# A change to a kernel

A Trainium2 kernel in raw Bass. Each change is traced through the code before it is run; then its result is given, and at the end why.

## The inputs

From the reference program:

~~~python
D_MODEL = 1024
BATCH = 1
SEQ = 512
DEPTH = 2
DEC_BATCH = 8
DEC_SEQ = 1
PAST_LEN = 4096
PAGE_SIZE = 128
N_AB = (DEPTH + 1) // 2
N_C = DEPTH // 2
EPS = 1e-6
D_A = D_MODEL // 2
CONV_W = 31
H_B = 4
D_BV = D_MODEL // 2
D_BK = D_BV // 2
DK_B = D_BK // H_B
DV_B = D_BV // H_B
GATE_RANK = 16
GATE_TAU = 16.0
GLA_CHUNK = 64
D_IN_AB = 2 * D_A + 2 * D_BK + 2 * D_BV + GATE_RANK
H_C = 16
D_NOPE = 64
D_ROPE = 32
D_V = 64
R_Q = 384
R_KV = 256
D_IN_C = R_Q + R_KV + D_ROPE
ROPE_BASE = 10000.0
MLA_SCALE = (D_NOPE + D_ROPE) ** -0.5
Q_BLOCK = 128
H_P = 8
N_KEYS = 128
N_EXPERTS = N_KEYS * N_KEYS
D_KEY = 256
D_HALF = D_KEY // 2
TOPK = 16
PEER_BLOCK = 128
kernel_name = 'hybrid_conv_gla_mla_peer_step'
~~~

The reference program's inputs, by name, type and shape:

~~~text
x_prompt: float32 [1, 512, 1024]
x_sample: float32 [8, 1, 1024]
cache_ckv: float32 [1, 320, 128, 256]
cache_kpe: float32 [1, 320, 128, 32]
state_conv: float32 [1, 8, 30, 512]
state_gla: float32 [1, 8, 4, 64, 128]
page_table: int32 [8, 32]
ab_norm: float32 [1, 1024]
ab_w_in: float32 [1, 1024, 2576]
conv_w: float32 [1, 31, 512]
conv_b: float32 [1, 512]
conv_ln_g: float32 [1, 512]
conv_ln_b: float32 [1, 512]
gla_w_gate: float32 [1, 16, 256]
gla_b_gate: float32 [1, 256]
gla_head_g: float32 [1, 128]
ab_w_out: float32 [1, 1024, 1024]
c_norm: float32 [1, 1024]
c_w_in: float32 [1, 1024, 672]
c_q_norm: float32 [1, 384]
c_kv_norm: float32 [1, 256]
c_w_q_b: float32 [1, 384, 1536]
c_w_uk: float32 [1, 256, 16, 64]
c_w_uv: float32 [1, 256, 16, 64]
c_w_out: float32 [1, 1024, 1024]
ffn_norm: float32 [2, 1024]
peer_w_q: float32 [2, 1024, 2048]
peer_keys: float32 [2, 8, 2, 128, 128]
peer_u: float32 [2, 16384, 1024]
peer_v: float32 [2, 16384, 1024]
final_norm: float32 [1024]
~~~

## The kernel

This version passes the check below. Parts that the changes do not touch are left out, as marked.

~~~python
from contextlib import ExitStack
import numpy as np
import concourse.bass as bass
from concourse import mybir
F32 = mybir.dt.float32
I32 = mybir.dt.int32
U32 = mybir.dt.uint32
ALU = mybir.AluOpType
ACT = mybir.ActivationFunctionType
AX = mybir.AxisListType
D_MODEL, SEQ, DEC_BATCH, PAST_LEN, PAGE = 1024, 512, 8, 4096, 128
EPS = 1e-6
D_A, CONV_W, H_B, D_BV, D_BK, DK_B, DV_B, GATE_RANK = 512, 31, 4, 512, 256, 64, 128, 16
GATE_TAU = 16.0
D_IN_AB = 2 * D_A + 2 * D_BK + 2 * D_BV + GATE_RANK
H_C, D_NOPE, D_ROPE, D_V, R_Q, R_KV = 16, 64, 32, 64, 384, 256
D_IN_C = R_Q + R_KV + D_ROPE
ROPE_BASE = 10000.0
MLA_SCALE = (D_NOPE + D_ROPE) ** -0.5
H_P, N_KEYS, D_KEY, D_HALF, TOPK = 8, 128, 256, 128, 16
N_EXPERTS = N_KEYS * N_KEYS
KC = D_MODEL // 128
TOK = SEQ + DEC_BATCH
NT = SEQ // 128
# ... lines 25 to 39 left out
    def sem(name):
        made.append(nc.alloc_semaphore(prefix + name))
        return made[-1]
# ... lines 43 to 56 left out
def even_layer(nc, w, out, ident, x_sb):
    with ExitStack() as ctx:
        def sb(name, shape, dt=F32):
            return ctx.enter_context(nc.sbuf_tensor("a_" + name, shape, dt))
        sem = signals(nc, ctx, "a_")
        arena = sb("arena", [128, KC * D_IN_AB])
        w_in = arena[:, :].rearrange("p (k n) -> p k n", k=KC)
        w_out = arena[:, 0:KC * D_MODEL].rearrange("p (k n) -> p k n", k=KC)
        cursor = [KC * D_MODEL]
        def carve(*dims):
            n = int(np.prod(dims))
# ... lines 68 to 90 left out
        own_seq = sb("own_seq", [DEC_BATCH, DEC_BATCH])
# ... lines 92 to 94 left out
        xs = scratch[:, 0:2 * D_MODEL].rearrange("p (b n) -> p b n", b=2)
# ... lines 96 to 124 left out
        def pair(t, rows=128):
            return t[0:rows, :].rearrange("p (b n) -> p b n", b=2)[:, :, 0:half]
        def halves(ap):
            return ap.rearrange("p (b n) -> p b n", b=2)
        def by_head(t, c, h):
            at = 512 * (h % 2) + 256 * (c % 2) + 128 * (h // 2)
            return ps[t][:, at:at + 128]
# ... lines 132 to 161 left out
        def _(sp):
            for (lo, hi), arrived in zip(W_IN_COLS, w_in_in):
                for k in range(KC):
                    sp.dma_start(w_in[:, k, lo:hi], w["ab_w_in"][0, 128 * k:128 * k + 128, lo:hi]).then_inc(arrived, 16)
            sp.dma_start(masks[:], w["level_masks"]).then_inc(masks_in, 16)
            sp.wait_ge(row_ps, NT + 1)
            sp.dma_start(w_out, w["ab_w_out"][0].rearrange("(k p) n -> p k n", p=128)).then_inc(w_out_in, 16)
# ... lines 169 to 171 left out
            sp.dma_start(out["new_conv_sample"][0, :, 0:PAD - 1, :], w["state_conv"][0, :, 1:PAD, :]).then_inc(stores, 16)
# ... lines 173 to 200 left out
        def _(act):
            act.dma_start(norm_col[:], w["ab_norm_cols"]).then_inc(small_in, 16)
            act.dma_start(conv_wc[:], w["conv_w_cols"]).then_inc(small_in, 16)
            act.dma_start(chan[:], w["chan_cols"]).then_inc(small_in, 16)
            act.dma_start(w_gate[:], w["gla_w_gate"][0]).then_inc(small_in, 16)
            act.dma_start(gate_b[:], w["gate_b_cols"]).then_inc(small_in, 16)
            act.dma_start(head_gain[:], w["gla_head_g"].to_broadcast([128, DV_B])).then_inc(small_in, 16)
            act.dma_start(own_seq[:], w["own_seq"]).then_inc(small_in, 16)
            act.dma_start(st_conv[:], w["state_conv_cols"]).then_inc(state_in, 16)
# ... lines 210 to 212 left out
            def channel_out(j):
# ... lines 214 to 219 left out
                elif j in (K0, K1):
                    ins = nc.scalar.copy(halves(kT[:, j - K0, :]), pair(src))
                elif j in (Q0, Q1):
# ... lines 223 to 264 left out
            for g in range(2):
                act.dma_start(s_smp[:, g], w["state_gla"][0, :, 2 * g:2 * g + 2].rearrange("b h k v -> (h k) b v")).then_inc(state_in, 16)
# ... lines 267 to 297 left out
        def _(dve):
# ... lines 299 to 304 left out
            for t in range(NT + 1):
                n = rows_of(t)
                nc.vector.tensor_tensor_reduce(u[0:n, 2 * (t % 2):2 * (t % 2) + 2, PAD:PAD + 512], x_sb[0:n, t, :].rearrange("p (a b) -> p a b", a=2),
                                               x_sb[0:n, t, :].rearrange("p (a b) -> p a b", a=2), 1.0 / D_MODEL, 0.0,
# ... lines 309 to 414 left out
            for c in range(NT):
# ... lines 416 to 418 left out
                for g in range(2):
                    for h in range(2):
                        rows = slice(64 * h, 64 * h + 64)
                        src = kv_bank(c)[rows, 256 * g + 128 * h:256 * g + 128 * h + 128]
                        if c == 0:
                            last = nc.vector.tensor_copy(state[rows, 1, g, :], src)
                        else:
                            last = nc.vector.scalar_tensor_tensor(out=state[rows, c + 1, g, :], in0=state[rows, c, g, :], scalar=bend[rows, g, c:c + 1],
# ... lines 427 to 447 left out
            def v_block(h):
                if h >= 2:
                    dve.wait_ge(skv_ps, h - 1)
                nc.vector.tensor_tensor(vblk[:, h % 2], bc(v[0:DEC_BATCH, NT, DV_B * h:DV_B * h + DV_B].unsqueeze(1), [DEC_BATCH, DEC_BATCH, DV_B]),
                                        bc(own_seq[:].unsqueeze(2), [DEC_BATCH, DEC_BATCH, DV_B]), ALU.mult).then_inc(vblk_ready, 1)
            v_block(0)
            v_block(1)
            for h in range(H_B):
                rows = slice(64 * (h % 2), 64 * (h % 2) + 64)
                dve.wait_ge(skv_ps, h + 1)
                dve.wait_ge(s_decayed, 2)
                nc.vector.tensor_tensor(s_smp[rows, h // 2], s_smp[rows, h // 2], ps[0][rows, :].rearrange("p (b v) -> p b v", b=DEC_BATCH), ALU.add).then_inc(skv_used, 1)
                if h + 2 < H_B:
                    v_block(h + 2)
            for h in range(H_B):
                dve.wait_ge(so_ps, h + 1)
                step(nc.vector.tensor_tensor(vblk[:, 0], ps[3][0:DEC_BATCH, :].rearrange("p (b v) -> p b v", b=DEC_BATCH),
                                             bc(own_seq[:].unsqueeze(2), [DEC_BATCH, DEC_BATCH, DV_B]), ALU.mult))
# ... lines 466 to 473 left out
        def _(pe):
            for t in range(NT + 1):
# ... lines 476 to 479 left out
                for k in range(KC):
                    last = nc.tensor.transpose(ps[2 + t % 2][:, 128 * k:128 * k + n], xs[0:n, t % 2, 128 * k:128 * k + 128], ident[0:n, 0:n])
                last.then_inc(xT_ps, 1)
            pe.wait_ge(xT_ready, NT + 1)
            def channel_job(j):
# ... lines 485 to 489 left out
                rows = GATE_RANK if j == GLOW else 128
                if j in (L0, L1):
                    pe.wait_ge(job_act, evacuated(GLOW)[1])
                for b in range(2):
                    dst = ps[j % 2][0:rows, 512 * b:512 * b + half]
# ... lines 495 to 497 left out
                    for k in range(KC):
                        last = nc.tensor.matmul(dst, w_in[:, k, JOB_COLS[j]:JOB_COLS[j] + rows], xT[:, k, half * b:half * b + half],
# ... lines 500 to 535 left out
            def last_rows():
                pe.wait_ge(xc_ready, 1)
                for c in range(4):
                    nc.tensor.transpose(ps[2][0:PAD, 128 * c:128 * c + 128], u[:, c, SEQ:SEQ + PAD], ident[:])
                    last = nc.tensor.transpose(ps[2][0:DEC_BATCH, 512 + 128 * c:512 + 128 * c + 128], u[:, c, PAD + SEQ:PAD + TOK], ident[:])
                last.then_inc(tail_ps, 1)
            for l in range(LEVELS + 1):
# ... lines 543 to 548 left out
                for cp in range(2):
# ... lines 550 to 552 left out
                    for c in (2 * cp, 2 * cp + 1):
                        for h in range(H_B):
                            rows = slice(64 * (h % 2), 64 * (h % 2) + 64)
                            last = nc.tensor.matmul(by_head(i % 2, c, h), k_[rows, h // 2, 128 * c:128 * c + 128],
                                                    q_[rows, h // 2, 128 * c:128 * c + 128], start=True, stop=True)
# ... lines 558 to 565 left out
            for c in range(NT):
                for g in range(2):
                    last = nc.tensor.transpose(ps[2][:, 256 * c + 128 * g:256 * c + 128 * g + 128], kD[:, g, 128 * c:128 * c + 128], ident[:])
            last.then_inc(kdt_ps, 1)
            pe.wait_ge(kdt_ready, 1)
            for g in range(2):
                last = nc.tensor.transpose(ps[2][0:DEC_BATCH, 128 * g:128 * g + 128], kT[:, g, SEQ:TOK], ident[:])
# ... lines 573 to 578 left out
            def b_transposed(t):
# ... lines 580 to 585 left out
                for c in range(4):
                    last = nc.tensor.transpose(ps[2][:, n * c:n * c + n], b_rows[0:n, t % 2, 128 * c:128 * c + 128], ident[0:n, 0:n])
                last.then_inc(bT_ps, 1)
            for t in range(NT):
# ... lines 590 to 593 left out
                for h in range(H_B):
                    rows = slice(64 * (h % 2), 64 * (h % 2) + 64)
                    dst = by_head(1 + 2 * (t % 2), 0, h)
                    last = nc.tensor.matmul(dst, attn[:, t // 2, h % 2, t % 2, 128 * (h // 2):128 * (h // 2) + 128], v[:, t, 128 * h:128 * h + 128], start=True, stop=(t == 0))
                    if t:
                        last = nc.tensor.matmul(dst, qB[rows, h // 2, 128 * t:128 * t + 128], state[rows, t, h // 2, :], start=False, stop=True)
# ... lines 600 to 605 left out
            for h in range(H_B):
                rows = slice(64 * (h % 2), 64 * (h % 2) + 64)
# ... lines 608 to 610 left out
                for b in range(2):
                    last = nc.tensor.matmul(ps[0][rows, 512 * b:512 * b + 512], k_rows[:, 64 * h:64 * h + 64],
# ... lines 613 to 615 left out
            for h in range(H_B):
                rows = slice(64 * (h % 2), 64 * (h % 2) + 64)
                if h:
                    pe.wait_ge(so_used, h)
                for b in range(2):
                    last = nc.tensor.matmul(ps[3][0:DEC_BATCH, 512 * b:512 * b + 512], qT[rows, h // 2, SEQ:TOK],
                                            s_smp[rows, h // 2, 4 * b:4 * b + 4, :].rearrange("p b v -> p (b v)"), start=True, stop=True)
# ... lines 623 to 636 left out
RING = 8
GROUP = 2
GROUPS = TOPK // GROUP
NEG = -3.0e38
def peer_layer(nc, w, layer, ident, x_sb):
    with ExitStack() as ctx:
        def sb(name, shape, dt=F32):
            return ctx.enter_context(nc.sbuf_tensor(f"p{layer}_{name}", shape, dt))
        def psum(name, shape):
            return ctx.enter_context(nc.psum_tensor(f"p{layer}_{name}", shape, F32))
        sem = signals(nc, ctx, f"p{layer}_")
        rows = sb("rows", [128, RING, 2 * D_MODEL])
        w_q = sb("w_q", [128, KC, H_P * D_KEY])
        keysT = sb("keysT", [128, 2 * H_P * N_KEYS])
        gain = sb("gain", [128, D_MODEL])
        zero = sb("zero", [128, 128])
        eps = sb("eps", [128, 1])
        iota16 = sb("iota16", [128, TOPK])
        spread = sb("spread", [DEC_BATCH, 128])
        gatherT = sb("gatherT", [128, DEC_BATCH])
        own_k = sb("own_k", [128, TOPK])
        x_cur = sb("x_cur", [128, D_MODEL])
        x_next = sb("x_next", [128, D_MODEL])
        xT = sb("xT", [128, KC, 128])
        xT_first = sb("xT_first", [128, KC, 128])
        sq = sb("sq", [128, D_MODEL])
# ... lines 663 to 687 left out
        ids_lo = sb("ids_lo", [128, TOPK // 2], U32)
        ids_hi = sb("ids_hi", [128, TOPK // 2], U32)
        gate = sb("gate", [128, TOPK])
        dots = sb("dots", [128, 4, GROUP])
        acts = sb("acts", [128, 4, GROUP])
        diag = sb("diag", [128, 4, GROUP, 128])
        acc = psum("acc", [128, D_MODEL])
        turn = psum("turn", [128, D_MODEL])
        q_bank = psum("q_bank", [128, 512])
        s_bank = psum("s_bank", [128, 512])
        loaded, w_q_first, w_q_in, zeroed = sem("loaded"), sem("w_q_first"), sem("w_q_in"), sem("zeroed")
        sq_ready, root_ready, xn_ready, xT_ps, xT_ready, xcur_ready = (sem("sq_ready"), sem("root_ready"), sem("xn_ready"), sem("xT_ps"), sem("xT_ready"), sem("xcur_ready"))
        q_ps, q_ready, s_ps, s_ready, routed, rel_ready, ex_ready = (sem("q_ps"), sem("q_ready"), sem("s_ps"), sem("s_ready"), sem("routed"), sem("rel_ready"), sem("ex_ready"))
        qT_ps, qT_ready, looked = sem("qT_ps"), sem("qT_ready"), sem("looked")
        rt, inv_ready, gates_ready, gate_copied = sem("rt"), sem("inv_ready"), sem("gates_ready"), sem("gate_copied")
# ... lines 703 to 712 stand in the diff
            sp.dma_start(gain[:], w["ffn_norm"][layer:layer + 1, :].to_broadcast([128, D_MODEL])).then_inc(loaded, 16)
            sp.dma_start(iota16[:], w["iota16"]).then_inc(loaded, 16)
            sp.dma_start(spread[:], w["spread"]).then_inc(loaded, 16)
            sp.dma_start(gatherT[:], w["gatherT"]).then_inc(loaded, 16)
            sp.dma_start(own_k[:], w["own_k"]).then_inc(loaded, 16)
            sp.dma_start(keysT[:], w["keysT"][layer]).then_inc(loaded, 16)
            for heads, arrived in (((0, 1), w_q_first), ((1, H_P), w_q_in)):
                cols = slice(D_KEY * heads[0], D_KEY * heads[1])
                for k in range(KC):
                    sp.dma_start(w_q[:, k, cols], w["peer_w_q"][layer, 128 * k:128 * k + 128, cols]).then_inc(arrived, 16)
        @block.gpsimd
# ... lines 724 to 754 stand in the diff
                n = rows_of(t) if isinstance(t, int) else 128
                if not first:
                    act.wait_ge(xn_ready, t)
                    act.sem_inc(paced_act, 1)
                nc.scalar.activation(sq[0:n, :], x_sb[0:n, t, :] if isinstance(t, int) else x_sb[:, bass.ds(t, 1), :].rearrange("p a n -> p (a n)"),
                                     ACT.Square, scale=D_MODEL ** -0.5, accum_out=rstd[0:n, :]).then_inc(sq_ready, 1)
                act.wait_ge(sq_ready, t + 1)
                nc.scalar.activation(rstd[0:n, :], rstd[0:n, :], ACT.Sqrt, bias=eps[0:n, :]).then_inc(root_ready, 1)
# ... lines 763 to 778 left out
            def gelu(i, g):
                act.wait_ge(dotted, i + 1)
                nc.scalar.activation(acts[:, g % 4, :], dots[:, g % 4, :], ACT.Gelu).then_inc(gelud, 1)
            def first_window(h):
                a, b = 2 * h + 1, 2 * h + 2
                i = h * GROUPS
# ... lines 785 to 795 left out
                for g in range(5, GROUPS):
                    gelu(i + g, g)
                exps(b, 128)
            def window(t, h, n, opens=False):
                m = (t + 1) * H_P + h
                i = (t * H_P + h) * GROUPS
# ... lines 802 to 813 left out
                for g in range(3, GROUPS - 1):
                    gelu(i + g, g)
                exps(m, n)
                gelu(i + GROUPS - 1, GROUPS - 1)
# ... lines 818 to 836 left out
            for g in range(H_P // GROUP):
                gelu(NT * H_P * GROUPS + g, g)
        @block.vector
        def _(dve):
            def after(sem_, value):
                dve.wait_ge(sem_, value)
                dve.sem_inc(paced_dve, 1)
            def prepare(t, inverses, first=False):
                n = rows_of(t) if isinstance(t, int) else 128
# ... lines 846 to 850 left out
                nc.vector.scalar_tensor_tensor(out=x_next[0:n, :], in0=x_sb[0:n, t, :] if isinstance(t, int) else x_sb[:, bass.ds(t, 1), :].rearrange("p a n -> p (a n)"),
                                               scalar=rstd[0:n, :], in1=gain[0:n, :], op0=ALU.mult, op1=ALU.mult).then_inc(xn_ready, 1)
            def route(r, m, n, h, inverses):
# ... lines 854 to 889 left out
                def lookup():
# ... lines 891 to 896 left out
                    nc.vector.tensor_tensor(hit[0:n].rearrange("p c k j -> p (c k) j"), bc(splitf[0:n].rearrange("p c k -> p (c k)").unsqueeze(2), [n, 2 * TOPK, TOPK]),
                                            bc(iota16[0:n, :].unsqueeze(1), [n, 2 * TOPK, TOPK]), ALU.is_equal).then_inc(looked, 1)
# ... lines 899 to 903 left out
                    if n == 128:
                        dst = ids[:, bass.ds(m * TOPK, TOPK)] if not isinstance(m, int) else ids[:, m * TOPK:m * TOPK + TOPK]
                    else:
                        dst = smp[0:n, 0, bass.ds(h * TOPK, TOPK)]
                    nc.vector.scalar_tensor_tensor(out=dst, in0=sel[0:n, 0, :], scalar=float(N_KEYS), in1=sel[0:n, 1, :], op0=ALU.mult, op1=ALU.add).then_inc(routed, 1)
                def softmax():
# ... lines 910 to 912 left out
                    if n == 128:
                        dst = gates[:, bass.ds(m * TOPK, TOPK)] if not isinstance(m, int) else gates[:, m * TOPK:m * TOPK + TOPK]
                    else:
                        dst = smp[0:n, 1, bass.ds(h * TOPK, TOPK)]
                    nc.vector.tensor_scalar(dst, ex[0:n, :], ex_inv[0:n, :], None, ALU.mult).then_inc(gates_ready, 1)
                return [first8, next8, pairs, lookup], softmax
            def dot(n, g, table=TOPK // RING):
                for j in range(GROUP):
                    k = g * GROUP + j
                    dve.wait_ge(rows_in[k % RING], (n * table + k // RING + 1) * 16)
                    last = nc.vector.tensor_tensor_reduce(rows[:, k % RING, 0:D_MODEL], rows[:, k % RING, 0:D_MODEL], x_cur[:], 1.0, 0.0,
                                                          ALU.mult, ALU.add, dots[:, g % 4, j:j + 1])
# ... lines 925 to 936 stand in the diff
                nc.vector.tensor_copy(dst[:], src).then_inc(sem_, 1)
            def take_gate(n, made):
                dve.wait_ge(gates_ready, made)
                after(diag_ready, n * GROUPS + 1)
                src = gates[:, n * TOPK:n * TOPK + TOPK] if isinstance(n, int) else gates[:, bass.ds(n * TOPK, TOPK)]
                nc.vector.tensor_copy(gate[:], src).then_inc(gate_copied, 1)
                dve.wait_ge(gate_copied, n + 1)
            def first_window(h):
                a, b = 2 * h + 1, 2 * h + 2
# ... lines 946 to 948 left out
                for g in range(GROUPS):
                    dot(h, g)
                    if g == 0:
                        copy_ids(ids_hi, h, 8, hi_ready)
                    else:
                        weigh(h * GROUPS + g - 1, g - 1)
                    if 1 <= g < 5:
                        parts_a[g - 1]()
                    if g == 4:
                        dve.wait_ge(routed, b)
                        copy_ids(ids_lo, h + 1, 0, lo_ready)
# ... lines 960 to 963 left out
                weigh(h * GROUPS + GROUPS - 1, GROUPS - 1)
                softmax_b()
            def window(t, h, rows_next, last_head=False, made=None):
                n = t * H_P + h
                m = n + H_P
                parts, softmax = route(m, m, rows_next, h, (t + 1) * (H_P + 1) + h + 2)
                take_gate(n, n + 1 if made is None else made)
                for g in range(GROUPS):
# ... lines 972 to 978 stand in the diff
                        weigh(n * GROUPS + g - 1, g - 1)
                    if 3 <= g < 7:
                        parts[g - 3]()
                softmax()
                weigh(n * GROUPS + GROUPS - 1, GROUPS - 1)
            def next_x(t):
                dve.wait_ge(dotted, t * H_P * GROUPS)
                nc.vector.tensor_copy(x_cur[:], x_next[:]).then_inc(xcur_ready, 1)
                dve.wait_ge(xcur_ready, t + 1)
            def add_to_x(t):
                n = rows_of(t) if isinstance(t, int) else 128
                xt = x_sb[0:n, t, :] if isinstance(t, int) else x_sb[:, bass.ds(t, 1), :].rearrange("p a n -> p (a n)")
                dve.wait_ge(acc_ready, t + 1)
# ... lines 992 to 997 stand in the diff
            nc.vector.tensor_copy(x_cur[:], x_next[:]).then_inc(xcur_ready, 1)
            parts, softmax = route(0, 0, 128, 0, 2)
            for part in parts:
                part()
            dve.wait_ge(routed, 1)
            copy_ids(ids_lo, 0, 0, lo_ready)
            softmax()
            prepare(1, 3)
# ... lines 1006 to 1014 left out
                next_x(t + 1)
                add_to_x(t)
            prepare(NT, NT * (H_P + 1) + 1)
            with dve.Fori(0, H_P - 1) as h:
                window(NT - 1, h, DEC_BATCH)
            window(NT - 1, H_P - 1, DEC_BATCH, last_head=True)
            dve.wait_ge(spread_ps, 1)
            nc.vector.tensor_tensor(smp_hit[:], q_bank[:, 0:256].rearrange("p (a k) -> p a k", k=TOPK), bc(own_k[:].unsqueeze(1), [128, 2 * H_P, TOPK]), ALU.mult).then_inc(smp_step, 1)
# ... lines 1023 to 1028 stand in the diff
            dve.wait_ge(dotted, NT * H_P * GROUPS)
            nc.vector.tensor_copy(x_cur[:], turn[:, :]).then_inc(xcur_ready, 1)
            add_to_x(NT - 1)
            dve.wait_ge(xcur_ready, NT + 1)
            dve.wait_ge(gate_copied, NT * H_P + 1)
            for g in range(H_P // GROUP):
                dot(NT * H_P, g)
                if g:
                    weigh(NT * H_P * GROUPS + g - 1, g - 1, wide=False)
            weigh(NT * H_P * GROUPS + 3, 3, wide=False)
            add_to_x(NT)
        @block.tensor
        def _(pe):
            def transpose_x(t):
                n = rows_of(t) if isinstance(t, int) else 128
                pe.wait_ge(xn_ready, t + 1)
                for k in range(KC):
                    last = nc.tensor.transpose(turn[:, 128 * k:128 * k + n], x_next[0:n, 128 * k:128 * k + 128], ident[0:n, 0:n])
                last.then_inc(xT_ps, 1)
                pe.wait_ge(xT_ready, t + 1)
            def queries(m, h, n, first=False, src=xT):
                if not first:
                    pe.wait_ge(qT_ready, m)
                for k in range(KC):
                    cols = w_q[:, k, bass.ds(h * D_KEY, D_KEY)]
                    last = nc.tensor.matmul(q_bank[0:n, 0:D_KEY], src[:, k, 0:n], cols, start=(k == 0), stop=(k == KC - 1))
                last.then_inc(q_ps, 1)
            def transpose_q(m, n):
                pe.wait_ge(q_ready, m + 1)
                pe.sem_inc(paced_pe, 1)
                for c in range(2):
                    last = nc.tensor.transpose(q_bank[:, 256 + 128 * c:256 + 128 * c + n], q_rows[0:n, 128 * c:128 * c + 128], ident[0:n, 0:n])
                last.then_inc(qT_ps, 1)
            def scores(m, h, n, first=False):
# ... lines 1063 to 1065 left out
                for c in range(2):
                    last = nc.tensor.matmul(s_bank[0:n, 128 * c:128 * c + 128], qT[:, c, 0:n], keysT[:, bass.ds((2 * h + c) * N_KEYS, N_KEYS)], start=True, stop=True)
                last.then_inc(s_ps, 1)
            def open_acc(t, n):
                pe.wait_ge(acc_used, t + 1)
                for b in range(2):
                    nc.tensor.matmul(acc[0:n, 512 * b:512 * b + 512], zero[:, 0:n], keysT[:, 0:512], start=True, stop=False)
            def close_acc(n):
                for b in range(2):
                    last = nc.tensor.matmul(acc[0:n, 512 * b:512 * b + 512], zero[:, 0:n], keysT[:, 0:512], start=False, stop=True)
                last.then_inc(acc_ready, 1)
            def experts(i, g, n):
# ... lines 1078 to 1083 stand in the diff
                    last.then_inc(rows_used, 1)
            def first_window(h):
                a, b = 2 * h + 1, 2 * h + 2
                i = h * GROUPS
                queries(a, h + 1, 128, src=xT_first)
                transpose_q(a, 128)
                scores(a, h + 1, 128)
                experts(i, 0, 128)
                experts(i + 1, 1, 128)
# ... lines 1093 to 1097 left out
                for g in range(4, GROUPS):
                    experts(i + g, g, 128)
            def spread_sample():
                pe.wait_ge(gates_ready, (NT + 1) * H_P)
                pe.wait_ge(routed, (NT + 1) * H_P)
                nc.tensor.matmul(q_bank[:, 0:256], spread[:], smp[:].rearrange("p c n -> p (c n)"), start=True, stop=True)
                for b in range(2):
                    last = nc.tensor.matmul(turn[:, 512 * b:512 * b + 512], spread[:], x_next[0:DEC_BATCH, 512 * b:512 * b + 512], start=True, stop=True)
                last.then_inc(spread_ps, 1)
            def window(t, h, n, opens=False, before_last=None):
                m = (t + 1) * H_P + h
                i = (t * H_P + h) * GROUPS
# ... lines 1110 to 1119 left out
                for g in range(2, GROUPS):
                    if g == GROUPS - 1 and before_last:
# ... lines 1122 to 1152 left out
            for g in range(H_P // GROUP):
                experts(NT * H_P * GROUPS + g, g, DEC_BATCH)
            close_acc(DEC_BATCH)
def latent_projections(nc, w, out, ident, x_sb, smp):
    with ExitStack() as ctx:
        def sb(name, shape, dt=F32):
            return ctx.enter_context(nc.sbuf_tensor("c_" + name, shape, dt))
        sem = signals(nc, ctx, "c_")
# ... lines 1161 to 1164 left out
        w_out = sb("w_out", [128, KC, D_MODEL])
# ... lines 1166 to 1168 left out
        cos2 = sb("cos2", [128, NT + 1, D_ROPE])
        sin2 = sb("sin2", [128, NT + 1, D_ROPE])
        eps = sb("eps", [128, 1])
        causal = sb("causal", [128, 128])
        o = sb("o", [128, D_MODEL])
        rstd = sb("rstd", [128, 1])
        rstd2 = sb("rstd2", [128, 2])
        xs = sb("xs", [128, D_MODEL])
# ... lines 1177 to 1205 left out
        def _(sp):
            for dst, name in ((norm_col, "c_norm_cols"), (qn_col, "q_norm_cols"), (cos2, "cos2"), (sin2, "sin2"), (causal, "causal")):
                sp.dma_start(dst[:], w[name]).then_inc(small_in, 16)
            sp.dma_start(kv_gain[:], w["c_kv_norm"].to_broadcast([128, R_KV])).then_inc(small_in, 16)
            sp.dma_start(w_in[:], w["c_w_in"][0].rearrange("(k p) n -> p k n", p=128)).then_inc(w_in_in, 16)
            sp.dma_start(w_qb[:], w["c_w_q_b"][0].rearrange("(k p) n -> p k n", p=128)).then_inc(wqb_in, 16)
            sp.dma_start(w_uk[:], w["c_w_uk"][0].rearrange("(k p) h n -> p k (h n)", p=128)).then_inc(wuk_in, 16)
            sp.dma_start(w_uv[:], w["c_w_uv"][0].rearrange("(k p) h n -> p k (h n)", p=128)).then_inc(wuk_in, 16)
            sp.dma_start(w_out[:], w["c_w_out"][0].rearrange("(k p) n -> p k n", p=128)).then_inc(wout_in, 16)
# ... lines 1215 to 1229 left out
        def _(act):
            def mean_square(t):
# ... lines 1232 to 1236 left out
                nc.scalar.activation(o[0:n, :], x_sb[0:n, t, :], ACT.Square, scale=D_MODEL ** -0.5, accum_out=rstd[0:n, :]).then_inc(sq_ready, 1)
# ... lines 1238 to 1282 left out
        def _(dve):
# ... lines 1284 to 1288 left out
            def rotate(dst, src, n, heads, t, tmp):
                c = bc(cos2[0:n, t, :].unsqueeze(1), [n, heads, D_ROPE])
                nc.vector.tensor_tensor(tmp[0:n, 1, 0:heads, 0:16], src[:, :, 16:32], bc(sin2[0:n, t, 0:16].unsqueeze(1), [n, heads, 16]), ALU.mult)
                nc.vector.tensor_tensor(tmp[0:n, 1, 0:heads, 16:32], src[:, :, 0:16], bc(sin2[0:n, t, 16:32].unsqueeze(1), [n, heads, 16]), ALU.mult)
# ... lines 1293 to 1367 left out
        def _(pe):
            def turn_rows(t):
                n = rows_of(t)
                pe.wait_ge(xs_ready, t + 1)
                for k in range(KC):
                    last = nc.tensor.transpose(ps[3][:, 128 * k:128 * k + n], xs[0:n, 128 * k:128 * k + 128], ident[0:n, 0:n])
                last.then_inc(xT_ps, 1)
            def project(t, part):
                n = rows_of(t)
                at, lo, hi = ((0, 0, R_Q), (512, R_Q, D_IN_C))[part]
                if part == 0:
                    pe.wait_ge(xT_ready, t + 1)
                for k in range(KC):
                    last = nc.tensor.matmul(ps[0][0:n, at:at + hi - lo], xT[:, k, 0:n], w_in[:, k, lo:hi], start=(k == 0), stop=(k == KC - 1))
# ... lines 1382 to 1387 left out
            for t in range(NT + 1):
                n = rows_of(t)
                pe.wait_ge(lat_ready, t + 1)
                for c in range(3):
                    nc.tensor.transpose(ps[3][:, 128 * c:128 * c + n], cq[0:n, 128 * c:128 * c + 128], ident[0:n, 0:n])
                for c in range(2):
                    nc.tensor.transpose(ps[3][:, 512 + 128 * c:512 + 128 * c + n], ckv[0:n, t % 2, 128 * c:128 * c + 128], ident[0:n, 0:n])
                nc.tensor.transpose(ps[3][0:96, 768:768 + n], kz[0:n, t % 2, :], ident[0:n, 0:n]).then_inc(latT_ps, 1)
# ... lines 1396 to 1419 left out
                for h in range(H_C):
                    last = nc.tensor.transpose(ps[h // 8][0:96, 128 * (h % 8):128 * (h % 8) + 128], q[:, h, :], ident[:])
# ... lines 1422 to 1426 left out
                def scores(h):
# ... lines 1428 to 1432 left out
                    nc.tensor.matmul(dst[:, 128 * t:128 * t + 128], ident[:], causal[:], start=False, stop=True).then_inc(s_ps, 1)
                def turn(h):
# ... lines 1435 to 1438 left out
                    for b in range(t + 1):
                        last = nc.tensor.transpose(ps[1][:, 512 * (i % 2) + 128 * b:512 * (i % 2) + 128 * b + 128], prob[:, i % 2, 128 * b:128 * b + 128], ident[:])
# ... lines 1441 to 1459 left out
                for k in range(KC):
                    last = nc.tensor.transpose(ps[3][:, 128 * k:128 * k + 128], o[:, 128 * k:128 * k + 128], ident[:])
# ... lines 1462 to 1469 left out
def latent_sample(nc, w, ident, x_sb, smp):
    B, NQ = DEC_BATCH, 4
    BUFS = 3
    KEYS_8 = 8
    PIECES = NP // KEYS_8
    NB = B * PIECES
    with ExitStack() as ctx:
        def sb(name, shape, dt=F32):
            return ctx.enter_context(nc.sbuf_tensor("d_" + name, shape, dt))
        sem = signals(nc, ctx, "d_")
        w_ukT = sb("w_ukT", [128, H_C // 2, R_KV])
# ... lines 1481 to 1483 left out
        spread = sb("spread", [KEYS_8, 128])
        part = sb("part", [128, 1])
        row_ids = sb("row_ids", [128, NB], I32)
        four = sb("four", [128, NQ])
        ones = sb("ones", [128, 128])
        past = sb("past", [128, BUFS, PIECES, KEYS_8 * (R_KV + D_ROPE)])
        def latent(b, slot, c=None):
            at, n = (R_KV * (slot % KEYS_8), R_KV) if c is None else (R_KV * (slot % KEYS_8) + 128 * c, 128)
            return past[:, b % BUFS, slot // KEYS_8, at:at + n]
        W_OUT_IN = (B - 3) % BUFS
        w_out = past[:, W_OUT_IN].rearrange("p s r -> p (s r)")[:, 0:KC * D_MODEL].rearrange("p (k n) -> p k n", k=KC)
# ... lines 1495 to 1530 left out
        def _(sp):
            sp.dma_start(table[:], w["page_cols"]).then_inc(table_in, 16)
            sp.dma_start(spread[:], w["spread"]).then_inc(table_in, 16)
            sp.dma_start(part[:], w["sixteenth"]).then_inc(table_in, 16)
            sp.dma_start(w_ukT[:], w["w_ukT"]).then_inc(loaded, 16)
            sp.dma_start(four[:], w["four"]).then_inc(loaded, 16)
            sp.dma_start(self_row[:].rearrange("a b r -> a (b r)"), smp["ckv"][:]).then_inc(row_in, 16)
            sp.dma_start(w_uv[:], w["c_w_uv"][0].rearrange("(k p) h n -> p k (h n)", p=128)).then_inc(wout_in, 16)
            sp.wait_ge(o_ps, B - 2)
            sp.dma_start(w_out, w["c_w_out"][0].rearrange("(k p) n -> p k n", p=128)).then_inc(wout_in, 16)
        @block.gpsimd
        def _(pool):
# ... lines 1543 to 1545 left out
            for b in range(B):
                if b >= BUFS:
                    pool.wait_ge(o_ps, b - BUFS + 1)
                for g in range(PIECES):
                    nc.gpsimd.indirect_dma_start(out=past[:, b % BUFS, g, :], out_offset=None, in_=w["cache_rows"],
                                                 in_offset=bass.IndirectOffsetOnAxis(ap=row_ids[:, PIECES * b + g:PIECES * b + g + 1], axis=0)
# ... lines 1552 to 1580 left out
        def _(dve):
# ... lines 1582 to 1589 left out
            nc.vector.tensor_tensor(qpT[:], bc(src.unsqueeze(2), [128, B, NQ, H_C]), bc(four[:].unsqueeze(1).unsqueeze(3), [128, B, NQ, H_C]), ALU.mult).then_inc(qp_ready, 1)
            dve.wait_ge(self_ready, 1)
            dve.wait_ge(consts, 2)
            def largest(b):
# ... lines 1594 to 1596 left out
                nc.vector.tensor_scalar(dmx[:], ident[0:H_C, 0:H_C], mx[:], None, ALU.mult).then_inc(dmx_ready, 1)
# ... lines 1598 to 1651 left out
        def _(pe):
            pe.wait_ge(table_ready, 1)
            nc.tensor.matmul(m_bank[:, 256:256 + NB], spread[:], table_f[:], start=True, stop=True).then_inc(ids_ps, 1)
            pe.wait_ge(ids_ready, 1)
            qn = smp["qn"][:].rearrange("p h n -> p (h n)")
            for a in range(H_C // 2):
                last = nc.tensor.transpose(m_bank[:, 8 * a:8 * a + 8], qn[:, 128 * a:128 * a + 128], ident[0:B, 0:B])
            last.then_inc(qnT_ps, 1)
            for h in range(H_C):
                last = nc.tensor.transpose(turn[1][:, 8 * h:8 * h + 8], smp["qp"][:, h].rearrange("p a d -> p (a d)"), ident[0:B, 0:B])
# ... lines 1662 to 1664 left out
            for h in range(H_C):
                rows = slice(64 * (h % 2), 64 * (h % 2) + 64)
                for c in range(2):
                    at = 512 * (h % 2) + 64 * c + 8 * (h // 2)
                    last = nc.tensor.matmul(turn[0][:, at:at + 8], w_ukT[rows, h // 2, 128 * c:128 * c + 128], qnT[rows, h // 2, :], start=True, stop=True)
# ... lines 1670 to 1685 left out
            def turn_max(b):
                pe.wait_ge(m1_ready, b + 1)
                nc.tensor.transpose(m_bank[0:H_C, 0:128], m1[:], ident[:]).then_inc(m1T_ps, 1)
# ... lines 1689 to 1701 left out
            def turn_out(b):
                pe.wait_ge(o_used, b + 1)
                for c in range(2):
                    last = nc.tensor.transpose(o_bank[b % 2][:, R_KV + H_C * c:R_KV + H_C * c + H_C], o_n[:, 128 * c:128 * c + 128], ident[0:H_C, 0:H_C])
                last.then_inc(olT_ps, 1)
            for b in range(B):
                def turn_pages(g):
# ... lines 1709 to 1715 left out
                    for p in range(NQ):
                        for c in range(2):
                            last = nc.tensor.transpose(turn[1 - i % 2][:, 256 * p + 128 * c:256 * p + 128 * c + 128], latent(b, NQ * g + p, c), ident[:])
                    last.then_inc(turn_ps, 1)
                def group_scores(g):
                    i = b * G + g
                    pe.wait_ge(turn_act if i % 2 else turn_dve, i // 2 + 1)
                    at = NQ * H_C * g
                    nc.tensor.matmul(s_bank[:, at:at + NQ * H_C], kpeT[:, g, :], qpT[:, b].rearrange("p a h -> p (a h)"), start=True, stop=False)
                    for p in range(NQ):
                        for c in range(2):
                            last = nc.tensor.matmul(s_bank[:, at + H_C * p:at + H_C * p + H_C], ckvT[:, i % 2, 256 * p + 128 * c:256 * p + 128 * c + 128], qlT[:, c, b, :],
# ... lines 1728 to 1731 left out
                for g in range(G):
                    if g % 2 == 0:
                        pe.wait_ge(past_in[b % BUFS][g // 2], 16 * (b // BUFS + 1))
                    last = nc.tensor.transpose(turn[0][:, 128 * g:128 * g + 128], past[:, b % BUFS, g // 2, KEYS_8 * R_KV + 128 * (g % 2):KEYS_8 * R_KV + 128 * (g % 2) + 128], ident[:])
# ... lines 1736 to 1763 left out
            for h in range(H_C):
                rows = slice(64 * (h % 2), 64 * (h % 2) + 64)
                for c in range(2):
                    last = nc.tensor.matmul(m_bank[rows, 8 * (h // 2):8 * (h // 2) + 8], w_uv[:, c, 64 * h:64 * h + 64], olT[:, c, h, :], start=(c == 0), stop=(c == 1))
# ... lines 1768 to 1773 left out
def sample_buffers(nc, ctx):
    def sb(name, shape):
        return ctx.enter_context(nc.sbuf_tensor("smp_" + name, shape, F32))
    return {"ckv": sb("ckv", [DEC_BATCH, R_KV]), "ckvT": sb("ckvT", [128, 2, DEC_BATCH]), "kpeT": sb("kpeT", [96, DEC_BATCH]),
            "qn": sb("qn", [DEC_BATCH, H_C, D_NOPE]), "qp": sb("qp", [DEC_BATCH, H_C, 4, D_ROPE])}
def final_norm(nc, w, out, x_sb):
    with ExitStack() as ctx:
        gain = ctx.enter_context(nc.sbuf_tensor("f_gain", [128, D_MODEL], F32))
        eps = ctx.enter_context(nc.sbuf_tensor("f_eps", [128, 1], F32))
        sq = ctx.enter_context(nc.sbuf_tensor("f_sq", [128, D_MODEL], F32))
        rstd = ctx.enter_context(nc.sbuf_tensor("f_rstd", [128, NT + 1], F32))
        sem = signals(nc, ctx, "f_")
# ... lines 1786 to 1792 left out
        def _(sp):
            sp.dma_start(gain[:], w["final_norm"].unsqueeze(0).to_broadcast([128, D_MODEL])).then_inc(gain_in, 16)
# ... lines 1795 to 1800 left out
        def _(act):
            act.wait_ge(eps_set, 1)
            for t in range(NT + 1):
# ... lines 1804 to 1806 left out
                nc.scalar.activation(sq[0:n, :], x_sb[0:n, t, :], ACT.Square, scale=D_MODEL ** -0.5, accum_out=rstd[0:n, t:t + 1]).then_inc(sq_ready, 1)
# ... lines 1808 to 1819 left out
def constants():
    p = np.arange(128)
    masks = np.zeros((128, LEVELS + 1, 128), np.int32)
# ... lines 1823 to 1826 left out
    masks[:, LEVELS, :] = np.eye(128)
    pos = np.full((128, NT + 1), PAST_LEN, np.float32)
    pos[:, 0:NT] = 128 * np.arange(NT)[None, :] + p[:, None]
    inv = np.power(np.float32(ROPE_BASE), -np.arange(D_ROPE // 2, dtype=np.float32) / np.float32(D_ROPE // 2)).astype(np.float32)
    ang = (pos[:, :, None] * inv).astype(np.float32)
    cos, sin = np.cos(ang).astype(np.float32), np.sin(ang).astype(np.float32)
    return {"cos2": np.concatenate([cos, cos], axis=2), "sin2": np.concatenate([-sin, sin], axis=2),
            "causal": np.where(p[None, :] <= p[:, None], 0.0, NEG_MASK).astype(np.float32),
            "four": (p[:, None] // D_ROPE == np.arange(4)[None, :]).astype(np.float32),
            "ident": np.eye(128, dtype=np.float32), "level_masks": masks,
            "own_seq": np.eye(DEC_BATCH, dtype=np.float32),
            "iota16": np.tile(np.arange(TOPK, dtype=np.float32), (128, 1)),
            "spread": (p[None, :] // TOPK == np.arange(DEC_BATCH)[:, None]).astype(np.float32),
            "gatherT": (p[:, None] // TOPK == np.arange(DEC_BATCH)[None, :]).astype(np.float32),
            "sixteenth": (p % TOPK).astype(np.float32)[:, None],
            "own_k": (p[:, None] % TOPK == np.arange(TOPK)[None, :]).astype(np.float32)}
def laid_out(a):
    def cols(v):
        return np.ascontiguousarray(v.reshape(-1, 128).T)
    return {
        "ab_norm_cols": lambda: cols(a["ab_norm"][0]),
        "conv_w_cols": lambda: np.ascontiguousarray(a["conv_w"][0].reshape(CONV_W, 4, 128).transpose(2, 1, 0)),
        "chan_cols": lambda: np.ascontiguousarray(np.stack([cols(a[n][0]) for n in ("conv_b", "conv_ln_g", "conv_ln_b")], axis=1)),
        "gate_b_cols": lambda: cols(a["gla_b_gate"][0]),
        "c_norm_cols": lambda: cols(a["c_norm"][0]),
# ... lines 1852 to 1859 stand in the diff
    }
def program(nc, w, out):
    with ExitStack() as ctx:
        ident = ctx.enter_context(nc.sbuf_tensor("ident", [128, 128], F32))
        x_sb = ctx.enter_context(nc.sbuf_tensor("x_sb", [128, NT + 1, D_MODEL], F32))
        x_in = ctx.enter_context(nc.semaphore("x_in"))
        with nc.Block() as block:
            @block.sync
            def _(sp):
                sp.dma_start(ident[:], w["ident"]).then_inc(x_in, 16)
                for t in range(NT):
                    sp.dma_start(x_sb[:, t, :], w["x_prompt"][0, 128 * t:128 * t + 128, :]).then_inc(x_in, 16)
                sp.dma_start(x_sb[0:DEC_BATCH, NT, :], w["x_sample"][:, 0, :]).then_inc(x_in, 16)
                sp.wait_ge(x_in, 16 * (NT + 2))
        even_layer(nc, w, out, ident, x_sb)
        peer_layer(nc, w, 0, ident, x_sb)
        with ExitStack() as odd:
            smp = sample_buffers(nc, odd)
            latent_projections(nc, w, out, ident, x_sb, smp)
# ... lines 1879 to 1885 stand in the diff
         "new_conv_prompt": (1, 1, PAD, D_A), "new_conv_sample": (1, DEC_BATCH, PAD, D_A),
         "new_gla_prompt": (1, 1, H_B, DK_B, DV_B), "new_gla_sample": (1, DEC_BATCH, H_B, DK_B, DV_B)}
def kernel(**inputs):
    import concourse.bacc as _bacc
    from concourse import mybir as _mybir
    from concourse.bass_utils import run_bass_kernel_spmd as _run
    arrays = {name: np.ascontiguousarray(a) for name, a in inputs.items() if name in _USED}
    arrays.update((k, a) for k, a in constants().items() if k in _USED)
    arrays.update((k, f()) for k, f in laid_out({n: np.asarray(a) for n, a in inputs.items()}).items() if k in _USED)
# ... lines 1895 to 1900 left out
~~~

## The check

Each version is built for the chip and then run in the instruction-level simulator with its race detector on. The run must end, and the outputs must be finite and agree with the reference within bounds. A version can fail by a data race, a semaphore race, a deadlock, NaN or inf, wrong values, a read of memory that it has not written, or a refusal by the build. The simulator fills memory that was never written with NaN and refuses most reads of bytes that still belong to an earlier tile.

## Change 1, to the kernel above

~~~diff
--- before.py
+++ after.py
@@ -703,10 +703,12 @@
         lo_ready, hi_ready, paced = sem("lo_ready"), sem("hi_ready"), sem("paced")
         paced_dve, paced_pe, paced_act = sem("paced_dve"), sem("paced_pe"), sem("paced_act")
         rows_in = [sem(f"rows_in{i}") for i in range(RING)]
+        v_in = [sem(f"v_in{i}") for i in range(RING)]
         dotted, gelud, diag_ready, rows_used, acc_ready, acc_used = (sem("dotted"), sem("gelud"), sem("diag_ready"), sem("rows_used"), sem("acc_ready"), sem("acc_used"))
         spread_ps, smp_step = sem("spread_ps"), sem("smp_step")
         N_LOADED = 16 * 6
         R_STEPS = 18
+        USED_0 = 7
         block = ctx.enter_context(nc.Block())
         @block.sync
         def _(sp):
@@ -724,31 +726,45 @@
         def _(pool):
             nc.gpsimd.memset(zero[:], 0.0).then_inc(zeroed, 1)
             nc.gpsimd.memset(eps[:], EPS).then_inc(zeroed, 1)
-            def gather(k, table_ids):
-                nc.gpsimd.indirect_dma_start(out=rows[:, k % RING, :], out_offset=None, in_=w[f"peer_uv{layer}"],
+            def gather_u(k, table_ids):
+                nc.gpsimd.indirect_dma_start(out=rows[:, k % RING, 0:D_MODEL], out_offset=None, in_=w[f"peer_u{layer}"],
                                              in_offset=bass.IndirectOffsetOnAxis(ap=table_ids[:, k % 8:k % 8 + 1], axis=0)
                                              ).then_inc(rows_in[k % RING], 16)
-            def slot_free(n, k):
-                pool.wait_ge(rows_used, n * TOPK + k - RING + 1)
-                pool.sem_inc(paced, 1)
-            pool.wait_ge(lo_ready, 1)
+            def gather_v(k, table_ids):
+                nc.gpsimd.indirect_dma_start(out=rows[:, k % RING, D_MODEL:2 * D_MODEL], out_offset=None, in_=w[f"peer_v{layer}"],
+                                             in_offset=bass.IndirectOffsetOnAxis(ap=table_ids[:, k % 8:k % 8 + 1], axis=0)
+                                             ).then_inc(v_in[k % RING], 16)
+            def ids_for(n, k):
+                if k == 0:
+                    pool.wait_ge(lo_ready, n + 1)
+                    pool.sem_inc(paced, 1)
+                if k == 8:
+                    pool.wait_ge(hi_ready, n + 1)
+                    pool.sem_inc(paced, 1)
+                return ids_lo if k < 8 else ids_hi
             for k in range(TOPK):
-                if k == 8:
-                    pool.wait_ge(hi_ready, 1)
+                at = ids_for(0, k)
                 if k >= RING:
-                    pool.wait_ge(rows_used, k - RING + 1)
-                gather(k, ids_lo if k < 8 else ids_hi)
+                    pool.wait_ge(dotted, (k - RING) // GROUP + 1)
+                gather_u(k, at)
+                if k >= RING:
+                    pool.wait_ge(rows_used, k - RING + 1 + USED_0)
+                gather_v(k, at)
             with pool.Fori(1, NT * H_P) as n:
                 for k in range(TOPK):
-                    if k % 8 == 0:
-                        pool.wait_ge(lo_ready if k == 0 else hi_ready, n + 1)
-                        pool.sem_inc(paced, 1)
-                    slot_free(n, k)
-                    gather(k, ids_lo if k < 8 else ids_hi)
+                    at = ids_for(n, k)
+                    pool.wait_ge(dotted, n * GROUPS + (k - RING) // GROUP + 1)
+                    pool.sem_inc(paced, 1)
+                    gather_u(k, at)
+                    pool.wait_ge(rows_used, n * TOPK + k - RING + 1 + USED_0)
+                    pool.sem_inc(paced, 1)
+                    gather_v(k, at)
             pool.wait_ge(lo_ready, NT * H_P + 1)
             for k in range(H_P):
-                pool.wait_ge(rows_used, NT * H_P * TOPK + k - RING + 1)
-                gather(k, ids_lo)
+                pool.wait_ge(dotted, NT * H_P * GROUPS + (k - RING) // GROUP + 1)
+                gather_u(k, ids_lo)
+                pool.wait_ge(rows_used, NT * H_P * TOPK + k - RING + 1 + USED_0)
+                gather_v(k, ids_lo)
         @block.scalar
         def _(act):
             def prepare(t, first=False):
@@ -925,12 +941,19 @@
                 last.then_inc(dotted, 1)
             def weigh(i, g, wide=True):
                 dve.wait_ge(gelud, i + 1)
+                dve.wait_ge(rows_used, (i - 3) * GROUP + USED_0)
+                if not isinstance(i, int):
+                    dve.sem_inc(paced_dve, 1)
                 for j in range(GROUP):
                     k = g * GROUP + j
                     dst, unit = (diag[:, g % 4, j, :], ident[:]) if wide else (diag[:, g % 4, j, 0:DEC_BATCH], gatherT[:])
                     last = nc.vector.tensor_scalar(dst, unit, acts[:, g % 4, j:j + 1], gate[:, k:k + 1], ALU.mult, ALU.mult)
                 last.then_inc(diag_ready, 1)
             def copy_ids(dst, n, at, sem_):
+                if at:
+                    dve.wait_ge(rows_used, n * TOPK + USED_0)
+                elif not isinstance(n, int):
+                    dve.wait_ge(v_in[RING - 1], n * 16 * (TOPK // RING))
                 if not isinstance(n, int):
                     dve.sem_inc(paced_dve, 1)
                 src = ids[:, n * TOPK + at:n * TOPK + at + 8] if isinstance(n, int) else ids[:, bass.ds(n * TOPK + at, 8)]
@@ -972,7 +995,7 @@
                     dot(n, g)
                     if g == 0:
                         copy_ids(ids_hi, n, 8, hi_ready)
-                    if g == 3 and not last_head:
+                    if g == 4 and not last_head:
                         dve.wait_ge(routed, n + 2)
                         copy_ids(ids_lo, n + 1, 0, lo_ready)
                     if g:
@@ -992,6 +1015,7 @@
                 nc.vector.tensor_tensor(xt, xt, acc[0:n, :], ALU.add).then_inc(acc_used, 1)
             dve.sem_inc(diag_ready, 1)
             dve.sem_inc(acc_used, 1)
+            dve.sem_inc(rows_used, USED_0)
             dve.wait_ge(loaded, N_LOADED)
             prepare(0, 1, first=True)
             dve.wait_ge(xn_ready, 1)
@@ -1023,6 +1047,7 @@
             dve.wait_ge(smp_step, 1)
             nc.vector.tensor_reduce(smp_own[:], smp_hit[:], AX.X, ALU.add).then_inc(smp_step, 1)
             dve.wait_ge(smp_step, 2)
+            dve.wait_ge(v_in[RING - 1], 16 * (TOPK // RING) * NT * H_P)
             nc.vector.tensor_copy(ids_lo[:], smp_own[:, 0:H_P]).then_inc(lo_ready, 1)
             dve.wait_ge(diag_ready, NT * H_P * GROUPS + 1)
             nc.vector.tensor_copy(gate[:, 0:H_P], smp_own[:, H_P:2 * H_P]).then_inc(gate_copied, 1)
@@ -1078,6 +1103,9 @@
                 pe.wait_ge(diag_ready, i + 2)
                 for j in range(GROUP):
                     k = g * GROUP + j
+                    pe.wait_ge(v_in[k % RING], (i - g) * (16 * (TOPK // RING) // GROUPS) + 16 * (k // RING + 1))
+                    if not isinstance(i, int):
+                        pe.sem_inc(paced_pe, 1)
                     for b in range(2):
                         last = nc.tensor.matmul(acc[0:n, 512 * b:512 * b + 512], diag[:, g % 4, j, 0:n], rows[:, k % RING, D_MODEL + 512 * b:D_MODEL + 512 * b + 512],
                                                 start=False, stop=False)
@@ -1852,8 +1880,10 @@
         "q_norm_cols": lambda: cols(a["c_q_norm"][0]),
         "w_ukT": lambda: np.ascontiguousarray(a["c_w_uk"][0].reshape(R_KV, H_C // 2, 128).transpose(2, 1, 0)),
         "keysT": lambda: np.ascontiguousarray(a["peer_keys"].transpose(0, 4, 1, 2, 3)).reshape(2, N_KEYS, -1),
-        "peer_uv0": lambda: np.concatenate([a["peer_u"][0], a["peer_v"][0]], axis=1),
-        "peer_uv1": lambda: np.concatenate([a["peer_u"][1], a["peer_v"][1]], axis=1),
+        "peer_u0": lambda: np.ascontiguousarray(a["peer_u"][0]),
+        "peer_u1": lambda: np.ascontiguousarray(a["peer_u"][1]),
+        "peer_v0": lambda: np.ascontiguousarray(a["peer_v"][0]),
+        "peer_v1": lambda: np.ascontiguousarray(a["peer_v"][1]),
         "cache_rows": lambda: np.concatenate([a["cache_ckv"][0].reshape(-1, 8 * R_KV), a["cache_kpe"][0].reshape(-1, 8 * D_ROPE)], axis=1),
         "page_cols": lambda: np.ascontiguousarray(a["page_table"].reshape(-1, 8).T),
         "state_conv_cols": lambda: np.ascontiguousarray(a["state_conv"][0].reshape(DEC_BATCH, PAD, 4, 128).transpose(3, 2, 0, 1)),
@@ -1879,7 +1909,7 @@
             latent_sample(nc, w, ident, x_sb, smp)
         peer_layer(nc, w, 1, ident, x_sb)
         final_norm(nc, w, out, x_sb)
-_USED = ['ab_norm_cols', 'ab_w_in', 'ab_w_out', 'c_kv_norm', 'c_norm_cols', 'c_w_in', 'c_w_out', 'c_w_q_b', 'c_w_uk', 'c_w_uv', 'cache_rows', 'causal', 'chan_cols', 'conv_w_cols', 'cos2', 'ffn_norm', 'final_norm', 'four', 'gate_b_cols', 'gatherT', 'gla_head_g', 'gla_w_gate', 'ident', 'iota16', 'keysT', 'level_masks', 'own_k', 'own_seq', 'page_cols', 'peer_uv0', 'peer_uv1', 'peer_w_q', 'q_norm_cols', 'sin2', 'sixteenth', 'spread', 'state_conv', 'state_conv_cols', 'state_gla', 'w_ukT', 'x_prompt', 'x_sample']
+_USED = ['ab_norm_cols', 'ab_w_in', 'ab_w_out', 'c_kv_norm', 'c_norm_cols', 'c_w_in', 'c_w_out', 'c_w_q_b', 'c_w_uk', 'c_w_uv', 'cache_rows', 'causal', 'chan_cols', 'conv_w_cols', 'cos2', 'ffn_norm', 'final_norm', 'four', 'gate_b_cols', 'gatherT', 'gla_head_g', 'gla_w_gate', 'ident', 'iota16', 'keysT', 'level_masks', 'own_k', 'own_seq', 'page_cols', 'peer_u0', 'peer_u1', 'peer_v0', 'peer_v1', 'peer_w_q', 'q_norm_cols', 'sin2', 'sixteenth', 'spread', 'state_conv', 'state_conv_cols', 'state_gla', 'w_ukT', 'x_prompt', 'x_sample']
 _OUTS = {"y_prompt": (1, SEQ, D_MODEL), "y_sample": (DEC_BATCH, 1, D_MODEL),
          "new_ckv_prompt": (1, 1, SEQ, R_KV), "new_kpe_prompt": (1, 1, SEQ, D_ROPE),
          "new_ckv_sample": (1, DEC_BATCH, 1, R_KV), "new_kpe_sample": (1, DEC_BATCH, 1, D_ROPE),
~~~

### Trace

1. The hunks in order.
 - Declarations: `v_in[0..7]` (eight semaphores) and `USED_0 = 7`.
 - Pool: the one gather into `rows` splits. `gather_u` fills columns 0:1024, signals `rows_in` and waits on `dotted`. `gather_v` fills columns 1024:2048, signals `v_in` and waits on `rows_used` shifted by 7.
 - `weigh`: new wait on `rows_used`.
 - `copy_ids`: new wait on `rows_used` (high half), or on `v_in[7]` (low half, register index only).
 - `window`: the low id copy moves from `g == 3` to `g == 4`.
 - Vector prologue: `dve.sem_inc(rows_used, USED_0)`.
 - Sample tail: wait on `v_in[7]`.
 - `experts`: wait on `v_in[k % RING]`.
 - Host: tables `peer_u0/1` and `peer_v0/1`, and `_USED`.

2. Tables. `w["peer_u{layer}"]` and `w["peer_v{layer}"]` exist in `laid_out` for layers 0 and 1, and all four names are in `_USED`. Each row has 1024 floats, equal to the destination half. The names and widths agree.

3. Meaning of `rows_used`. The vector queue adds 7 once. `last.then_inc(rows_used, 1)` stands in the `j` loop of `experts`, so the value is 7 + r after r rows. Could the 7 race with TensorE's first increment? That increment follows `pe.wait_ge(diag_ready, i + 2)`, which for i=0 needs 2: one from the prologue and one from `weigh(0,0)`, issued later on the vector queue than the `sem_inc`. These are ordered.

4. `weigh` waits for `(i - 3) * GROUP + 7`. For i=0 this is 1; for i=3 it is 7, met by the prologue. For i=4 it is 9, meaning 2 rows used, so group 0 has left `diag` slot 0. For i=256 it is 513, meaning 506 rows, which is groups 0 to 252. Group 252 was the last user of slot 0, so the count is exact.

5. `gather_u` slot reuse. For n=0, k=8 it waits `dotted >= 1`, so k=0,1 are read. For k=15, `(7)//2 + 1 = 4`, so k=6,7 are read. For n=1, k=0, `8 - 4 + 1 = 5`: group 4 (k=8,9) of window 0 is read. The U half is read only by `dot`, so this closes by `last.then_inc(dotted, 1)`.

6. `gather_v` slot reuse. For k=8 it waits 8, one row used. For k=15 of window n it waits `16n + 15`, meaning 16n + 8 rows used, so row 7 has been multiplied. For k=14 it waits `16n + 14`, meaning 16n + 7 rows. TensorE is the only reader of the V half, so the reuse is safe.

7. `experts` wait. `(i - g) * (32 // 8) + 16 * (k // 8 + 1)`: window n has i - g = 8n, giving 32n + 16 for k < 8 and 32n + 32 for k >= 8. `v_in[7]` is 32n after n complete windows, 32n + 16 once k=7 lands, and 32n + 32 once k=15 lands. The numbers match.

8. High id copy. At g=0 of window n it waits `16n + 7`, so all 16n earlier rows are used. The last of them depends on `weigh(... GROUPS - 1)` at the end of window n-1, already issued earlier on the vector queue. No cycle is visible there, and the readers of `ids_hi` have finished.

9. Low id copy. `copy_ids(ids_lo, n + 1, 0, lo_ready)` with a register index waits `v_in[7] >= (n + 1) * 32`. By step 7 that needs gather k=15 of window n, although only k=7 reads `ids_lo`. Can k=15 land before this wait passes?

10. In `first_window` the order at g=4 is `dot`, then `weigh(h * GROUPS + g - 1, g - 1)` for group 3, then the copy. With group 3 weighed, TensorE may use rows 6 and 7, value 16h + 15 is reachable, and k=15 may be gathered. `gather_u(15)` needs 4 groups dotted, also done. From the printed lines this does not block; part of TensorE's order (lines 1093 to 1097) is left out.

11. In `window` the order differs. At g=4: `dot(n, 4)`, then `if g == 4 and not last_head:` with the copy, and only afterwards `if g: weigh(n * GROUPS + g - 1, g - 1)`, which is group 3. At the copy only groups 0, 1 and 2 of this window are weighed.
 - Rows used can reach at most 16n + 6, so `rows_used` is at most 16n + 13.
 - `gather_v(13)` waits 16n + 13 and passes.
 - `gather_v(14)` waits 16n + 14 and blocks Pool, so `gather_v(15)` is never issued.
 - `v_in[7]` stays at 32n + 16, while the vector queue waits for 32n + 32.

12. Does the branch apply? It is taken under `elif not isinstance(n, int)`. The printed loop `with dve.Fori(0, H_P - 1) as h: window(NT - 1, h, DEC_BATCH)` has a register h and `last_head=False`. Its first trip has n=24: the wait is for 25 * 32 = 800, and the reachable value is 24 * 32 + 16 = 784. Earlier windows in lines 1006 to 1014 are left out, but any with a register index meets the same wait.

13. Could anything else break the ring? `weigh` of group 3 is issued by the same vector block after the blocked wait. TensorE's group 3 needs `diag_ready >= i + 2`, which only that `weigh` supplies beyond the single prologue unit. Group 3 at i = 8n + 3 needs 8n + 5; groups through 8n + 2 plus the prologue give 8n + 4. The extra 7 in `rows_used` appears in Pool's threshold too, so it gives no slack. Nobody else increments `v_in[7]`. The cycle is closed: vector on `v_in[7]`, Pool on `rows_used`, TensorE on `diag_ready`, vector.

14. Remaining places. The tail wait `16 * 2 * 32 = 1024` comes after the last window, whose `last_head` skips the copy and whose weighs are all issued, so it is reachable. Sample gathers k=0..7 wait on `rows_used` up to `512 + 7 - 8 + 1 + 7 = 519`, meaning 512 rows, also reachable.

15. Weighing. The slot arithmetic and the table split hold; no race was found before the stop. The low id copy in `window` waits for a gather that needs a `weigh` placed after it on the same queue, on every schedule. The forecast is a deadlock in the first PEER layer, at its first register-indexed `window` at g=4.

Verdict before the run: it deadlocks (chance of passing: 3 in 100).

### Result

The version deadlocked.

~~~text
DeadlockException: Deadlock detected!
simulate(): machine quiescent with 6 timeline(s) still parked — deadlock:
  Core 0: DVE waits for PL, PL waits for PE, PE waits for DVE.
  The program has branches, so an instruction said to be still to come may never run.
  Core 0: DVE is stuck at I-3145 (EventSemaphore, just before kernel.py:960): p0_v_in7 (Sem146) is 272 and must be >= 288. PL I-1861 (DMACopy, kernel.py:734) adds 16 on each pass of its loop, and PL is stuck in that loop at I-1952; 2 more instructions would add to it.
  Core 0: PL is stuck at I-1952 (EventSemaphore, just before kernel.py:734): p0_rows_used (Sem150) is 141 and must be >= 142. PE I-4241 (Matmult, kernel.py:1110) adds 1 on each pass of its loop, and PE is stuck in that loop at I-4293; 87 more instructions would add to it.
  Core 0: PE is stuck at I-4293 (EventSemaphore, just before kernel.py:1110): p0_diag_ready (Sem149) is 68 and must be >= 69. DVE I-3072 (TensorScalarPtr, kernel.py:950) adds 1 on each pass of its loop, and DVE is stuck in that loop at I-3145; 27 more instructions would add to it.
  Core 0: ACT is stuck at I-2210 (Activation, kernel.py:797): p0_dotted (Sem147) is 69 and must be >= 70. DVE I-13520 (ISA, kernel.py:939) adds 1 on each pass of its loop, and DVE is stuck in that loop at I-3145; 27 more instructions would add to it.
  ... the rest is left out
~~~

## Trying a fix

Step 11 found it. At n = 8, DVE needs `p0_v_in7` 288 and has 272; Pool needs `p0_rows_used` 142 and has 141; PE needs `p0_diag_ready` 69 and has 68. Only group 3's `weigh` supplies that unit, so it must precede the low copy, as in `first_window`.

~~~diff
--- before.py
+++ after.py
@@ -996,9 +996,9 @@
                     if g == 0:
                         copy_ids(ids_hi, n, 8, hi_ready)
+                    if g:
+                        weigh(n * GROUPS + g - 1, g - 1)
                     if g == 4 and not last_head:
                         dve.wait_ge(routed, n + 2)
                         copy_ids(ids_lo, n + 1, 0, lo_ready)
-                    if g:
-                        weigh(n * GROUPS + g - 1, g - 1)
                     if 3 <= g < 7:
                         parts[g - 3]()
~~~

Group 3's `weigh` raises `diag_ready` to 8n + 5, so PE can use rows 6 and 7, Pool can issue `gather_v(15)`, and `v_in[7]` can reach 32n + 32. The full wait still protects every reader of `ids_lo`. No buffer or count changes. The remaining risk is a later race or a wait at a tile boundary or in the sample tail, partly in left-out lines; `first_window` already ran this order, so passing is likely. Chance of passing: 86 in 100.

The patched version passed the check.

The pass confirms that moving the low copy behind group 3's `weigh` ends the deadlock; the patched version was not run on a chip. The patch cures the fault but keeps more order than needed: the copy still waits for k = 15, though k = 7 is the last reader of `ids_lo`. It gives up copying before that `weigh`. So the `weigh` must come before the copy only while the copy waits for k = 15: a wait for 32n + 16 needs no `weigh` of group 3. The sample tail also waits for k = 15, without a cycle. That `first_window` ran with the register wait rests on left-out lines.

## Why change 1 failed

The deciding rule comes from the code: a wait must not need an increment that depends on work later on its own queue. Before the change one gather filled both halves of a row, and `dot` of group 3 had waited on `rows_in` for k = 7 before the copy, so no wait on the V half was needed. A chip would hang too, since these are real semaphore waits.

The trace in hindsight. The forecast of a deadlock was right. Steps 11 and 13 decided it, and they hold.

Step 9's "only k=7" holds for the two gathers that `v_in[7]` counts in a window, k = 7 and k = 15; gathers k = 0 to 7 all read `ids_lo`. Step 12 computed the printed loop and left the earlier windows open because their lines are left out; the result puts the first stop in window 8. Step 10 judged that `first_window` does not block, partly on left-out TensorE lines; the stop only in window 8 agrees. Step 14's tail was not reached in the failing run; the patched version got past it.

To carry over. When a shared gather is split and a new wait guards reuse of its index buffer, count which gather the threshold names. Check that this gather needs nothing, through the other engines, that stands later on the waiting queue.
